# A change to a kernel

A Trainium2 kernel in raw Bass. Each change is traced through the code before it is run; then its result is given, and at the end why.

## The inputs

From the reference program:

~~~python
D_MODEL = 1024
BATCH = 1
SEQ = 256
DEPTH = 2
D_POOL = D_MODEL // 2
POOL_WINDOWS = (2, 4, 8, 16)
N_POOL_GROUPS = len(POOL_WINDOWS)
POOL_GROUP = D_POOL // N_POOL_GROUPS
D_ATTN = D_MODEL // 2
HEAD_DIM = 64
N_HEADS = D_ATTN // HEAD_DIM
DILATED_PATTERNS = ((128, 1), (512, 4), (2048, 16))
Q_BLOCK = 128
D_IN = D_POOL + 3 * D_ATTN
D_FF = 2816
N_EXPERTS = 8
TOP_K = 2
D_FF_EXPERT = 3584
EPS = 1e-6
N_DENSE = (DEPTH + 1) // 2
N_MOE = DEPTH // 2
D_MIX = D_MODEL
N_HEADS_A = 4
N_HEADS_B = 4
N_HEADS_C = D_MIX // HEAD_DIM - N_HEADS_A - N_HEADS_B
ROPE_DIM = HEAD_DIM // 4
ROPE_THETA = 500000.0
MOBA_BLOCK = 256
MOBA_TOPK = 3
DSA_TOPK = 256
IDX_HEADS = 8
IDX_DIM = 64
N_MOD = 9
RMS_EPS = 1e-6
NEG = -1e30
D_IN_2 = sum(SPLIT_SIZES)
_drawn_inputs = setup_inputs
def setup_inputs(seed=0):
    out = dict(first_inputs(seed))
    for name, value in second_inputs(seed + 1).items():
        if name != "x":
            out[name + "_2"] = value
    return out
def setup_inputs(seed=0):
    import zlib
    import numpy as np
    out = dict(_drawn_inputs(seed))
    spreads = {}
    factors = {'b_ada_2': 2.671, 'norm_g_2': 2.771, 'qk_g_2': 8.0, 'out_g_2': 4.263}
    for name, (base, spread) in spreads.items():
        noise = np.random.default_rng([zlib.crc32(name.encode()), seed]).standard_normal(out[name].shape)
        drawn = base * np.exp(spread * noise) if base else spread * noise
        out[name] = __import__('jax').numpy.asarray(drawn.astype(out[name].dtype))
    for name, factor in factors.items():
        out[name] = (out[name] * factor).astype(out[name].dtype)
    return out
~~~

## The kernel

This version passes the check below. Parts that the changes do not touch are left out, as marked.

~~~python
from contextlib import ExitStack
import concourse.bass as bass
import numpy as np
from concourse import mybir
P = 128
T = 256
D = 1024
KB = D // P
TT = T // P
D_FF = 2816
D_FFX = 3584
NE = 8
IDX = 8
NS = 4
TILE = 3072
FB = TILE // KB // P
COLS = FB * P
HD = 64
# ... lines 19 to 26 left out
IN1_F, IN1_V = 4, (384, 128)
IN2_F, IN2_V = 7, (384, 384, 264)
IN1 = IN1_F + len(IN1_V)
IN2 = IN2_F + len(IN2_V)
IN_TILES = ([("f", i) for i in range(IN1_F)] + [("v", i) for i in range(len(IN1_V))],
# ... lines 32 to 36 left out
OUTP = -(-KB // FB)
FF = D_FF // P
FX = D_FFX // P
ADA_PER = 2 * MODB // 4
# ... lines 41 to 50 left out
HEAD_AT = {n: i for i, n in enumerate(HEADS)}
SECOND_AT = {n: i for i, n in enumerate(n for n in HEADS if HEADS[n] in FFN_STAGE)}
CAT_ORDER = (0, 1, 2, 3, 4, 5, 6, 7), (4, 5, 6, 7, 0, 1, 2, 3)
CAT_FIRST = 4, 6
# ... lines 55 to 76 left out
def build(nc, x_in, wstream, astream, crow, wpool, wrouter, vectors, consts, out):
# ... lines 78 to 83 left out
    with ctx:
# ... lines 85 to 94 left out
        a_hi = sb("a_hi", [P, KB, T], fp32r)
        a_lo = sb("a_lo", [P, KB, T], fp32r)
        sq = sb("sq", [P, KB, T])
# ... lines 98 to 101 left out
        vtok = sb("vtok", [P, TT, 1032])
        sm = sb("sm", [P, 4, T])
        st_l = [sq[:, 4 * i:4 * i + 3, :].rearrange("p k t -> p (k t)")[:, j * (T + P):(j + 1) * (T + P)]
                for i in range(2) for j in range(2)]
        sm2 = (sm, sq[:, 4:8, :])
# ... lines 107 to 111 left out
        select = (sb("select0", [P, P]), sq[:, 3, :])
# ... lines 113 to 121 left out
        place = sq[:, :, :].rearrange("p e (t c) -> p e t c", t=TT)
        ada_w = proj[:, 0:ADA_SLOTS * D // T, :].rearrange("p k t -> p (k t)").rearrange(
            "p (s n) -> p s n", s=ADA_SLOTS)
        silu_row = vtok[:, 0, 0:D]
        htok = vtok[:, :, 0:D]
# ... lines 127 to 129 left out
        wd_hi, wd_lo = (a.rearrange("p (b d) t -> p b (d t)", b=2) for a in (a_hi, a_lo))
# ... lines 131 to 136 left out
        both = sb("both", [P, 3 * KB + 1])
# ... lines 138 to 141 left out
        wp = proj[:, 16:20, :].rearrange("p (g h) (i f) -> p (g h i) f", g=4, i=2)
# ... lines 143 to 149 left out
        ps = ctx.enter_context(nc.psum_tensor("ps", [P, 8, 512], fp32))
# ... lines 151 to 164 left out
        consts_loaded = sem("consts_loaded")
# ... lines 166 to 187 left out
        in_ready = sem("in_ready")
        in_copied = sem("in_copied")
        d_ready = sem("d_ready")
        z_ready = sem("z_ready")
# ... lines 192 to 196 left out
        p_ready = sem("p_ready")
# ... lines 198 to 272 left out
            instruction.then_inc(chain[name], 1)
            engine.wait_ge(chain[name], counts[name])
        def chunks_before(f):
            return f * FF - (FF if f > 1 else 0)
        def moe_tile(n):
            return (STARTS[MOE_STAGE] + n) % NS, 16 * ((STARTS[MOE_STAGE] + n) // NS + 1)
        GATHER, SCATTER, TURN = (8, 11), (3, 6), (14, 17, 20, 23)
        UP = 2 * KB * P
        def ffn_loop(n):
            lead = 2 + (n - 3) % NS
            return lead, (n - 1 - lead) // NS
        def in_units(m):
            f, v = (IN1_F * FB, len(IN1_V) * TT) if m < 2 else (IN2_F * FB, len(IN2_V) * TT)
            return f, v
        UNITS_BEFORE = [0]
        for m in range(4):
            UNITS_BEFORE.append(UNITS_BEFORE[-1] + sum(in_units(m)))
        def up_part(c):
            return 2 * c - 1 if c else 0
        def down_part(c, n):
            return 2 * n - 1 if c == n - 1 else 2 * c + 2
        UNITS = []
        for tiles in IN_TILES:
            units = []
            for i, (kind, j) in enumerate(tiles):
# ... lines 298 to 303 stand in the diff
        not_last = {}
        n_ready = 0
        for m in range(4):
            for u in range(sum(in_units(m))):
                n_ready += not unit_tile(m, u)[1]
                not_last[m, u] = n_ready
        def wait_unit(engine, m, u):
            i, last = unit_tile(m, u)
            if last:
                engine.wait_ge(split_used, i + 1)
            else:
                engine.wait_ge(in_ready, not_last[m, u])
        def stick_bank(n):
            return (0, 1, 6, 7)[n % 4]
        def index_bank(i):
            return 4 + (i % 2 if i < 8 else i % 4)
        def head_part(n, half):
            if HEADS[n] in FFN_STAGE:
                return slice(half * D, (half + 1) * D)
            cut = UP if n else TILE // 2
            return slice(half * cut, cut + half * (TILE - cut))
        def norm_at(n):
            return n - (n > 4)
        def head_half(n, k):
            if HEADS[n] not in FFN_STAGE and n:
# ... lines 329 to 332 left out
        for stage in Y_STAGE:
            if stage == MOE_STAGE:
                continue
            for k in range(KB):
                last = k == KB - 1 or (stage not in FFN_STAGE and k % FB == FB - 1)
                done += not last
                Y_COUNT[stage, k] = (last, SPLITS[stage + 1] if stage in FFN_STAGE
                                     else SPLITS[stage] + k // FB + 1) if last else (last, done)
        block = ctx.enter_context(nc.Block())
        @block.sync
        def _(sp):
# ... lines 344 to 349 left out
            for dst, src in ((cst[:, :], consts), (wp[:, :, :], wpool), (wr[:, :, :], wrouter)):
                sp.dma_start(dst, src).then_inc(consts_loaded, 16)
# ... lines 352 to 367 left out
        def _(pool):
# ... lines 369 to 375 left out
            def norm(n):
                for i in range(3):
                    pool.wait_ge(sq_ready, KB * norm_at(n) + 2 * i + 2)
                    nc.gpsimd.tensor_tensor(sq[:, 2 * i, :], sq[:, 2 * i, :], sq[:, 2 * i + 1, :], ALU.add)\
# ... lines 380 to 393 left out
            def windows(m):
                pool.wait_ge(in_copied, UNITS_BEFORE[m] + 4)
                if m == 0:
                    pool.wait_ge(consts_loaded, 16 * 3)
                src = upad
                for i, step in enumerate((1, 2, 4, 8)):
                    dst = win[i % 2]
                    after(pool, "pool", nc.gpsimd.tensor_tensor(
                        dst[:, i:4, 16:16 + T], src[:, i:4, 16:16 + T],
                        src[:, i:4, 16 - step:16 - step + T], ALU.add))
                    after(pool, "pool", nc.gpsimd.tensor_scalar(
                        sq[:, i, 16:T], dst[:, i, 32:16 + T], 0.5 / step, None, ALU.mult))
                    after(pool, "pool", nc.gpsimd.tensor_tensor(
                        sq[:, i, 0:16], dst[:, i, 16:32], C("invcnt")[:, i * 16:(i + 1) * 16], ALU.mult))
                    src = dst
                nc.gpsimd.tensor_tensor(sq[:, 0:4, :], sq[:, 0:4, :], upad[:, :, 16:16 + T],
                                        ALU.subtract).then_inc(d_ready, 1)
            def ropes(m):
                n = len(PAIRS) * (m - 2)
                for i, (b, w) in enumerate(PAIRS):
# ... lines 414 to 460 left out
        def _(act):
            act.wait_ge(x_loaded, 16 * 2)
            act.wait_ge(const_set, 4)
            def head(n, half, unused=True):
# ... lines 465 to 469 left out
                nc.scalar.activation(w_hi[:, q % 2, at], ring[:, STARTS[stage] % NS, at], ACT.Copy)\
                    .then_inc(head_hi, 1)
            def norm(n):
# ... lines 473 to 478 left out
                for k in range(KB):
                    if n:
                        act.wait_ge(x_ready, KB * (n - 1 - (n == 5)) + k + 1)
                    nc.scalar.activation(sq[:, k, :], xT[:, k, :], ACT.Square,
                                         scale=both[:, KB + k:KB + k + 1] if n == 5 else D ** -0.5)\
# ... lines 484 to 503 left out
                elif n >= 5:
                    for k in range(KB):
# ... lines 506 to 510 left out
                        nc.scalar.activation(a_hi[:, k, :], sq[:, k, :], ACT.Identity, bias=shift)\
# ... lines 512 to 522 left out
                    nc.scalar.activation(hT[:, k, :], xT[:, k, :], ACT.Square).then_inc(final_sq, 1)
            def second(n, half):
                stage, at = HEADS[n], slice(half * D, (half + 1) * D)
                r, q = (STARTS[stage] + 1) % NS, (SPLITS[stage] + 1) % 2
                act.wait_ge(split_used, SPLITS[stage])
                act.wait_ge(tile_in[r], 16 * ((STARTS[stage] + 1) // NS + 1))
                return nc.scalar.activation(w_hi[:, q, at], ring[:, r, at], ACT.Copy)
            def split_input(name, src, ready, before):
                for k in range(KB):
                    act.wait_ge(ready, before + k + 1)
                    nc.scalar.activation(a_hi[:, k, :], src[:, k, :], ACT.Copy).then_inc(ah_ready, 1)
            def hi(stage, i, a, b):
                act.wait_ge(tile_in[(STARTS[stage] + i) % NS], 16 * ((STARTS[stage] + i) // NS + 1))
                q = SPLITS[stage] + i
                nc.scalar.activation(w_hi[:, q % 2, a:b], ring[:, (STARTS[stage] + i) % NS, a:b], ACT.Copy)\
                    .then_inc(hi_ready, 1)
            def hi_tile(stage, i):
                if i < STREAM[stage]:
                    for h in range(2):
                        hi_half(stage, i, h)
            def hi_half(stage, i, h):
                q = SPLITS[stage] + i
                if q >= 2:
                    act.wait_ge(split_used, q - 1)
                hi(stage, i, h * TILE // 2, (h + 1) * TILE // 2)
# ... lines 548 to 564 stand in the diff
                            dst, scale = upad[:, at, 16:16 + T], 1.0
# ... lines 566 to 572 stand in the diff
                        elif m >= 2 and i + 2 == STREAM[stage]:
                            hi_tile(stage + 1, 0)
                    if m >= 2:
                        between_units(m, n)
            def between_units(m, n):
                if n == 7:
                    act.wait_ge(in_copied, UNITS_BEFORE[m] + 8)
                    nc.scalar.activation(sq[:, :, :], proj[:, 0:8, :], ACT.Square, scale=HD ** -0.5)\
                        .then_inc(qsq_ready, 1)
                if n == 9:
                    act.wait_ge(qss_ready, m - 1)
                    nc.scalar.activation(norm_s[0:16, 0, :], SS[0:16, 0:T], ACT.Sqrt, bias=vec[0:16, EPS_AT:EPS_AT + 1])\
                        .then_inc(qstd_ready, 1)
                    nc.scalar.preload_act_table_set("natural_log_exp_and_others")
                for i in INDEX_JOBS.get(n, ()):
                    nk, at = P * (i // 8 + 1), 16 * (m - 2) + i
                    act.wait_ge(il_ready, at + 1)
                    if at >= 8:
                        act.wait_ge(ir_used, at - 7)
                    nc.scalar.activation(relu_l[:, i % 8, 0:nk], ps[:, index_bank(i), 0:nk], ACT.Relu)\
                        .then_inc(ir_ready, 1)
            def softmax_units(m, block0, between):
                for i in range(5):
                    if i < 4:
                        u, nk = 4 * m + i, P * (i % 2 + 1)
# ... lines 598 to 603 left out
                    if i > 0:
# ... lines 605 to 608 left out
                        nc.scalar.activation(
                            pT[:, :, 0:tt + 1, :],
                            ps[:, 2:4, :].rearrange("p b (h k t) -> p (b h) k t", h=2, k=TT)[:, :, 0:tt + 1, :],
                            ACT.Copy).then_inc(pt_copied, 1)
# ... lines 613 to 617 left out
                        nc.scalar.activation(
                            cat[:, b:b + 2, tt * P:(tt + 1) * P],
                            ps[:, 4 + u % 2, 0:T].rearrange("p (b t) -> p b t", b=2), ACT.Copy)\
                            .then_inc(o_copied, 1)
                        if tt == 1:
                            act.wait_ge(o_copied, u + 1)
                            if m < 2:
                                squares, scale = (proj[:, 12:14, :] if b == 4 else sq[:, 0:2, :]), 1.0
                            else:
                                squares, scale = cat_sq[:, b:b + 2, :], HD ** -0.5
                            nc.scalar.activation(squares, cat[:, b:b + 2, :], ACT.Square, scale=scale)\
# ... lines 629 to 631 left out
            def first_root(m):
                act.wait_ge(css_ready, 2 * m + 1)
                if m < 2:
                    nc.scalar.activation(proj[:, 14, :], SS[:, 0:T], ACT.Sqrt, scale=1.0 / 512, bias=V("eps"))\
                        .then_inc(cstd_ready, 1)
                else:
                    nc.scalar.activation(sq[0:16, 0, :], SS[0:16, 0:T], ACT.Sqrt, bias=vec[0:16, EPS_AT:EPS_AT + 1])\
                        .then_inc(cstd_ready, 1)
            def second_root(m):
                act.wait_ge(css_ready, 2 * m + 2)
                if m < 2:
                    nc.scalar.activation(proj[:, 15, :], ps[:, 7, 0:T], ACT.Sqrt, scale=1.0 / 512, bias=V("eps"))\
                        .then_inc(cstd_ready, 1)
                else:
                    nc.scalar.activation(sq[0:16, 1, :], SS[0:16, T:2 * T], ACT.Sqrt, bias=vec[0:16, EPS_AT:EPS_AT + 1])\
                        .then_inc(cstd_ready, 1)
            def cat_hi(m, part):
                for p in part:
                    k = CAT_ORDER[m // 2][p]
                    act.wait_ge(cat_ready, KB * m + p + 1)
                    nc.scalar.activation(a_hi[:, k, :], cat[:, k, :], ACT.Copy).then_inc(ah_ready, 1)
            def cat_norm(m):
                cat_hi(m, range(4, CAT_FIRST[m // 2]))
                second_root(m)
                cat_hi(m, range(CAT_FIRST[m // 2], KB))
                if m < 2:
# ... lines 658 to 666 stand in the diff
                                                 ps[:, 6 + j, :].rearrange("p (b t) -> p b t", b=2),
                                                 ACT.Copy).then_inc(z_copied, 1)
                    if i == 1:
                        act.wait_ge(z_copied, 2 * (m + 1))
                        nc.scalar.activation(sq[:, 0:4, :], cat[:, 0:4, :], ACT.Square).then_inc(csq_ready, 1)
                    if i in (1, 2, 3):
                        hi_half(IN_STAGE[m] + 1, (i - 1) // 2, (i - 1) % 2)
                    if i == 4:
                        cat_hi(m, range(4))
                softmax_units(m, 4, between)
                cat_norm(m)
            def mixer2(m):
                in_copies(m)
                for h in range(10):
                    n = 8 * (m - 2) + h
                    if h < 8:
                        act.wait_ge(zt_ready, n + 1)
                        if n >= 4:
                            act.wait_ge(sp_ready, n - 3)
                        z = ps[:, stick_bank(n), 0:T + P]
                        term = st_l[n % 4]
                        after(act, "act", nc.scalar.activation(term, z, ACT.Abs))
                        after(act, "act", nc.scalar.activation(term, term, ACT.Exp, scale=-1.0))
                        nc.scalar.activation(term, term, ACT.Ln, bias=1.0).then_inc(l_ready, 1)
                    if h > 1:
# ... lines 692 to 695 left out
                        nc.scalar.activation(st_d[:, g % 2, 3, :], st_d[:, g % 2, 1, :], ACT.Exp,
                                             scale=-1.0).then_inc(a_exp, 1)
                        if h % 2 and h >= 5:
                            copy_sticks(m, (h - 2) // 2 - 1)
                def between(i):
                    if i == 0:
                        copy_sticks(m, 3)
                        act.wait_ge(co_copied, 4 * (m - 1))
                        nc.scalar.activation(cat_sq[:, 4:8, :], cat[:, 4:8, :], ACT.Square, scale=HD ** -0.5)\
# ... lines 705 to 711 left out
            def copy_sticks(m, pair):
                act.wait_ge(co_ready, 8 * (m - 2) + 2 * pair + 2)
                nc.scalar.activation(cat[:, 4 + pair, :], ps[:, 4 + pair % 2, 0:T], ACT.Copy)\
                    .then_inc(co_copied, 1)
            def ffn(f, n):
                base, stage = chunks_before(f), FFN_STAGE[f]
                q0, i0 = SPLITS[stage], STARTS[stage]
                def chunk(c, r=0, last=False):
                    s, nx = (i0 + c) % NS, (i0 + c + 1) % NS
                    rt_ = 16 // NS
                    if c and not last:
                        act.wait_ge(gu_ready, r + (base + c))
                        act.wait_ge(tile_in[nx], r * rt_ + 16 * ((i0 + c + 1) // NS + 1))
                        nc.scalar.activation(w_hi[:, (q0 + c + 1) % 2, 0:UP], ring[:, nx, 0:UP], ACT.Copy)\
# ... lines 726 to 732 left out
                    nc.scalar.activation(w_hi[:, (q0 + c) % 2, UP:TILE], ring[:, s, UP:TILE], ACT.Copy)\
# ... lines 734 to 745 left out
                for c in range(lead, n - 1):
                    chunk(c)
                    if f == 2 and c == FINAL_AT:
                        act.wait_ge(final_ss, 1)
                        nc.scalar.activation(norm_s[:, 0, :], SS[:, T:2 * T], ACT.Sqrt, scale=1.0 / D, bias=V("eps"))\
                            .then_inc(final_std, 1)
                chunk(n - 1, last=True)
            def up_hi_half(n, r, half):
                s, n_in = moe_tile(n)
                act.wait_ge(tile_in[s], r * (16 * FX // NS) + n_in)
                nc.scalar.activation(up_hi[:, n % 2, half * D:(half + 1) * D], ring[:, s, half * D:(half + 1) * D],
                                     ACT.Copy).then_inc(xup_hi, 1)
            def down_hi(n, r):
                s, n_in = moe_tile(n)
                act.wait_ge(tile_in[s], r * (16 * FX // NS) + n_in)
                nc.scalar.activation(wd_hi[:, n % 2, :], ring[:, s, UP:TILE], ACT.Copy).then_inc(xdown_hi, 1)
# ... lines 762 to 775 left out
            def tokens(n_e, r, half, bank):
                act.wait_ge(xg_ready, r * 2 + (2 * n_e + half + 1))
                nc.scalar.activation(he_hi[:, n_e % 2, 4 * half:4 * half + 4, :],
                                     ps[:, bank, :].rearrange("p (k c) -> p k c", k=4), ACT.Copy)\
                    .then_inc(xg_hi, 1)
            def moe_fast():
                def expert(n_e, r, last=False):
                    for c in range(FX):
# ... lines 784 to 794 left out
                        nc.scalar.activation(hid_hi[:, n % 2, 0:CAP], ps[:, 6, 0:CAP], ACT.Copy)\
# ... lines 796 to 798 left out
                        if n_e and c < 2:
                            act.wait_ge(xdown_done, r * FX + (n_e * FX + 2))
                            nc.scalar.activation(ye[:, c * 512:(c + 1) * 512],
                                                 ps[:, 2 * ((n_e - 1) % 2) + c, :], ACT.Copy).then_inc(ye_ready, 1)
                        for half in range(2):
                            if not last and c == GATHER[half] + 1:
                                tokens(n_e + 1, r, half, 7)
                        if n_e == 0 and c - 1 in TURN:
                            i = TURN.index(c - 1)
                            act.wait_ge(gp_ready, i + 1)
                            nc.scalar.activation(scatter[:, 2 * i:2 * i + 2, :],
                                                 ps[:, 7, :].rearrange("p (e t) -> p e t", e=2),
                                                 ACT.Copy).then_inc(gp_copied, 1)
# ... lines 812 to 816 left out
                for c in range(2):
                    nc.scalar.activation(ye[:, c * 512:(c + 1) * 512], ps[:, 2 * ((NE - 1) % 2) + c, :], ACT.Copy)\
                        .then_inc(ye_ready, 1)
            def moe():
                tokens(0, 0, 0, 6)
                tokens(0, 0, 1, 7)
# ... lines 823 to 836 left out
            for i in range(4):
                act.wait_ge(ht_ready, i + 1)
                nc.scalar.activation(htok[:, i // 2, (i % 2) * 512:(i % 2 + 1) * 512], ps[:, 4 + i % 2, :],
                                     ACT.Copy).then_inc(ht_copied, 1)
# ... lines 841 to 851 left out
        def _(dve):
# ... lines 853 to 860 left out
            def norm(n):
# ... lines 862 to 864 left out
                elif n < 3:
# ... lines 866 to 881 left out
                def scaled(k):
# ... lines 883 to 886 left out
                    else:
                        by = both[:, 2 * KB + k:2 * KB + k + 1] if n == 5 else gs[:, n - 5, k:k + 1]
                        nc.vector.scalar_tensor_tensor(sq[:, k, :], xT[:, k, :], by, norm_s[:, 1, :],
                                                       ALU.mult, ALU.mult).then_inc(normed, 1)
                def rest(k):
                    dve.wait_ge(ah_ready, KB * e + k + 1)
                    if n >= 5:
                        dve.wait_ge(normed, KB * (n - 5) + k + 1)
                        at = s_at(k)
                        nc.vector.scalar_tensor_tensor(
                            a_lo[:, k, :], sq[:, k, :], mod[:, (n - 5) // 3, at:at + 1], a_hi[:, k, :],
                            ALU.add, ALU.subtract).then_inc(as_ready, 1)
                    else:
                        dve.wait_ge(h_ready, KB * n + k + 1)
                        nc.vector.tensor_tensor(a_lo[:, k, :], hT[:, k, :], a_hi[:, k, :],
# ... lines 902 to 979 left out
            def cat_norm(m):
                first = CAT_FIRST[m // 2]
                e = SPLIT_INPUTS.index(f"c{m}")
                def root(g):
# ... lines 984 to 986 left out
                    else:
                        nc.vector.reciprocal(sq[0:16, g, :], sq[0:16, g, :]).then_inc(root_ready, 1)
# ... lines 989 to 998 left out
                def rest(p):
# ... lines 1000 to 1002 left out
                    nc.vector.tensor_tensor(a_lo[:, k, :], cat[:, k, :], a_hi[:, k, :],
                                            ALU.subtract).then_inc(as_ready, 1)
                root(0)
                for p in range(first):
# ... lines 1007 to 1009 left out
                for p in range(first):
                    rest(p)
                root(1)
                scaled(first)
                for p in range(first + 1, KB):
# ... lines 1015 to 1023 left out
            def mixer1(m):
                lo_tiles(IN_STAGE[m], range(2, STREAM[IN_STAGE[m]]))
                dve.wait_ge(consts_loaded, 16 * 3)
# ... lines 1027 to 1029 left out
            def mixer2(m):
# ... lines 1031 to 1052 left out
                def indexed(i):
# ... lines 1054 to 1061 left out
                    nc.vector.scalar_tensor_tensor(select[tt][:, 0:nk], relu_l[:, i % 8, 0:nk],
                                                   vtok[:, tt, i % 8:i % 8 + 1], so_far,
# ... lines 1064 to 1083 left out
                dve.wait_ge(in_copied, UNITS_BEFORE[m] + 17)
# ... lines 1085 to 1254 left out
            def tokens(n_e, r, half, bank):
                dve.wait_ge(xg_hi, r * 2 + (2 * n_e + half + 1))
                at = slice(4 * half, 4 * half + 4)
                nc.vector.tensor_tensor(he_lo[:, n_e % 2, at, :],
                                        ps[:, bank, :].rearrange("p (k c) -> p k c", k=4),
                                        he_hi[:, n_e % 2, at, :], ALU.subtract).then_inc(xg_lo, 1)
            def moe_fast():
# ... lines 1262 to 1268 left out
                def spot(dst, row, _, signal, e, tt):
                    nc.vector.tensor_scalar(dst[:, e, tt, :], C("slots"), rt[:, 1, tt, e:e + 1],
                                            rt[:, row, tt, e:e + 1], ALU.is_equal, ALU.mult).then_inc(signal, 1)
                def add(n_e, r, half, bank):
# ... lines 1273 to 1275 left out
                    nc.vector.tensor_tensor(x4, x4, ps[:, bank:bank + 2, :].rearrange("p b (h t) -> p (b h) t", h=2),
                                            ALU.add).then_inc(ys_added, 1)
                def expert(n_e, r, last=False):
                    for c in range(FX):
# ... lines 1280 to 1293 left out
                        for half in range(2):
                            if n_e and c == SCATTER[half] + 1:
                                add(n_e - 1, r, half, 2 * ((n_e - 1) % 2))
                            if not last and c == GATHER[half] + 1:
                                tokens(n_e + 1, r, half, 7)
# ... lines 1299 to 1310 left out
            def moe():
# ... lines 1312 to 1314 left out
                tokens(0, 0, 0, 6)
                tokens(0, 0, 1, 7)
# ... lines 1317 to 1366 left out
            def modulation(g):
                cols = slice(g * ADA_PER, (g + 1) * ADA_PER)
                dve.wait_ge(ada_used, (g + 1) * ADA_PER)
                after(dve, "dve", nc.vector.tensor_tensor(mod_all[:, cols], mod_all[:, cols],
                                                          V("b_ada", g * ADA_PER, ADA_PER), ALU.add))
                for n in ((0,), (1, 2), (3,), (4, 5))[g]:
                    l, j = divmod(n, 3)
                    scale = mod[:, l, (3 * j + 1) * KB:(3 * j + 2) * KB]
                    nc.vector.scalar_tensor_tensor(gs[:, n, :], scale, 1.0, V("norm_g", n * KB, KB),
# ... lines 1376 to 1412 left out
        def _(pe):
            mm = nc.tensor.matmul
            pe.wait_ge(x_loaded, 16 * 2)
            pe.wait_ge(const_set, 4)
            def mm3(o, stationary, moving, start, stop):
                mm(o, stationary[0], moving[0], start=start, stop=False, skip_group_check=True)
                mm(o, stationary[0], moving[1], start=False, stop=False, skip_group_check=True)
                return mm(o, stationary[1], moving[0], start=False, stop=stop, skip_group_check=True)
            def parts(stage, i, a, b):
                q = (SPLITS[stage] + i) % 2
                return w_hi[:, q, a:b], w_lo[:, q, a:b]
# ... lines 1424 to 1428 left out
            def norm(n):
                for i, k in enumerate((0, 2, 6, 4, 7)):
# ... lines 1431 to 1434 left out
                    ins = mm(SS[:, 0:T], ones[:, :], sq[:, k, :], start=i == 0, stop=i == 4)
                ins.then_inc(ss_ready, 1)
                if n in HEADS:
                    if n == 5:
                        final_sum(0)
                    for _ in range(4 if n == 5 else 8):
                        mm(ps[:, 7, 0:T], ones[:, :], xT[:, 0, :] if n == 0 else C("cos"), start=True, stop=True)
            def final_sum(k0):
                for k in range(k0, k0 + 4):
                    pe.wait_ge(final_sq, k + 1)
                    ins = mm(SS[:, T:2 * T], ones[:, :], hT[:, k, :], start=k == 0, stop=k == KB - 1,
                             skip_group_check=True)
                return ins
            def wait_head(n, k):
                half = head_half(n, k)
                if half is not None:
                    pe.wait_ge(head_lo, 2 * HEAD_AT[n] + half + 1)
                wait_input(f"n{n}", k)
            def wait_h(n, k):
                pe.wait_ge(h_ready, KB * n + k + 1)
            def inproj(m, n):
                u = UNITS_BEFORE[m]
                stage = IN_STAGE[m]
                for b in range(FB):
                    if u + b >= 4:
                        pe.wait_ge(in_copied, u + b - 3)
                for k in range(KB):
                    wait_head(n, k)
                    for b in range(FB):
                        at = k * COLS + b * P
                        ins = mm3(ps[:, (u + b) % 4, 0:T], parts(stage, 0, at, at + P),
                                  (a_hi[:, k, :], a_lo[:, k, :]), k == 0, k == KB - 1)
                        if k == KB - 1:
# ... lines 1468 to 1491 stand in the diff
                    pe.wait_ge(qsq_ready, l + 1)
                    head_sums(qss_ready, sq, range(KB))
                for j in ROPE_JOBS.get(n, ()):
                    b, w = PAIRS[j]
                    i = len(PAIRS) * l + j
                    if b < KB:
                        pe.wait_ge(qk_ready, 8 * l + b + w)
                    else:
                        pe.wait_ge(in_copied, UNITS_BEFORE[m] + b + w)
                    if j == 1:
                        pe.wait_ge(qstd_ready, l + 1)
                    if i >= 2:
                        pe.wait_ge(rope_ready, i - 1)
                    mm(ps[:, 7 - j % 2, 0:w * T], C("rot"), proj[:, b:b + w, :], start=True, stop=True)\
                        .then_inc(rot_ready, 1)
                for p in SPREAD_JOBS.get(n, ()):
                    pe.wait_ge(root_ready, 3 * l + 1)
                    if p >= 2:
                        pe.wait_ge(qk_ready, 8 * l + 2 * p - 2)
                    for b in (2 * p, 2 * p + 1):
                        ins = mm(ps[:, 4 + p % 2, (b % 2) * T:(b % 2 + 1) * T], C("spread")[0:16, b * P:(b + 1) * P],
                                 norm_s[0:16, 1, :], start=True, stop=True)
                    ins.then_inc(spread_ready, 1)
                for i in INDEX_JOBS.get(n, ()):
                    at = 16 * l + i
# ... lines 1517 to 1521 left out
                    elif i == 8:
                        pe.wait_ge(rope_ready, len(PAIRS) * (l + 1))
                        pe.wait_ge(ir_ready, at)
                    elif i >= 12:
                        pe.wait_ge(ir_ready, at - 3)
                    elif 2 <= i < 8:
                        pe.wait_ge(ir_ready, at - 1)
                    mm(ps[:, index_bank(i), 0:P * (tt + 1)], proj[r:r + HD, 8 + j // 2, tt * P:(tt + 1) * P],
                       proj[r:r + HD, 12, 0:P * (tt + 1)], start=True, stop=True).then_inc(il_ready, 1)
            def outproj(m):
# ... lines 1532 to 1535 left out
                for p, k in enumerate(CAT_ORDER[m // 2]):
# ... lines 1537 to 1545 left out
                    for b in range(FB):
                        at = k * COLS + b * P
                        ins = mm3(Y[:, b, :], parts(stage, 0, at, at + P),
                                  (a_hi[:, k, :], a_lo[:, k, :]), p == 0 and b % 2 == 0, p == KB - 1)
# ... lines 1550 to 1553 left out
                for i in range(1, OUTP):
                    for b in range(min(FB, KB - i * FB)):
                        for k in range(KB):
# ... lines 1557 to 1559 left out
                            ins = mm3(Y[:, i * FB + b, :], parts(stage, i, at, at + P),
                                      (a_hi[:, k, :], a_lo[:, k, :]), k == 0, k == KB - 1)
                        ins.then_inc(split_used if Y_COUNT[stage, i * FB + b][0] else y_done, 1)
            def fill(bank, n):
                for _ in range(n):
                    mm(ps[:, bank, 0:T], ones[:, :], C("cos"), start=True, stop=True)
            def scores(u, tt, qb, kb):
                nk = P * (tt + 1)
                if u:
                    pe.wait_ge(s_used, u)
                for h in range(4):
                    r = (h % 2) * HD
                    ins = mm(ps[:, h % 2, (h // 2) * T:(h // 2) * T + nk],
                             proj[r:r + HD, qb + h // 2, tt * P:(tt + 1) * P],
                             proj[r:r + HD, kb + h // 2, 0:nk], start=True, stop=True)
                ins.then_inc(s_ready, 1)
            def turned(u, tt):
                pe.wait_ge(p_ready, u + 1)
                for i in range(4):
                    for kt in range(tt + 1):
                        at = (i % 2) * T + kt * P
                        ins = nc.tensor.transpose(ps[:, 2 + i // 2, at:at + P],
                                                  sm2[u % 2][:, i, kt * P:(kt + 1) * P], C("ident"))
                ins.then_inc(pt_ready, 1)
            def values(u, tt, v0):
                pe.wait_ge(pt_copied, u + 1)
                if u >= 2:
                    pe.wait_ge(o_copied, u - 1)
                for h in range(4):
                    r = (h % 2) * HD
                    for kt in range(tt + 1):
                        ins = mm(ps[r:r + HD, 4 + u % 2, (h // 2) * P:(h // 2 + 1) * P],
                                 vtok[:, kt, v0 + h * HD:v0 + (h + 1) * HD], pT[:, 2 * (h % 2) + h // 2, kt, :],
                                 start=kt == 0, stop=kt == tt)
# ... lines 1594 to 1605 stand in the diff
                        if m >= 2 and u == 0:
                            pe.wait_ge(arg_ready, 8 * (m - 1))
                            pe.wait_ge(co_copied, 4 * (m - 1))
                        if u == 2 and m < 2:
                            pe.wait_ge(o_copied, 4 * m + 1)
                            fill(4, 1)
                        turned(4 * m + u, u % 2)
# ... lines 1613 to 1618 stand in the diff
                            fill(4 + u % 2, 1 if m < 2 and u == 2 else 2)
                        if m >= 2 and u == 3:
                            cat_spread(m, 0)
                        values(4 * m + u, u % 2, (IDX if m >= 2 else 0) + 256 * (u // 2))
            def sums(m, part):
                if m < 2:
                    pe.wait_ge(csq_ready, 3 * m + max(part, 1))
                    if part < 2:
                        ins = column_sums(SS[:, 0:T], sq[:, 2 * part:2 * part + 2, :], part == 0, part == 1)
                    else:
                        ins = column_sums(ps[:, 7, 0:T], proj[:, 12:14, :] if part == 2 else sq[:, 0:2, :],
                                          part == 2, part == 3)
                    if part % 2:
                        ins.then_inc(css_ready, 1)
                elif part < 2:
                    pe.wait_ge(csq_ready, 3 * m + part + 1)
                    head_sums(css_ready, cat_sq, ((4, 5, 6, 7), (0, 1))[part], part == 0, part == 1)
                elif part == 3:
                    pe.wait_ge(csq_ready, 3 * m + 3)
                    head_sums(css_ready, cat_sq, (2, 3), at=T)
            def column_sums(o, squares, start=True, stop=True):
                for b in range(2):
                    ins = mm(o, ones[:, :], squares[:, b, :], start=start and b == 0, stop=stop and b == 1)
                return ins
            def cat_spread(m, g):
                l = m - 2
                pe.wait_ge(root_ready, 3 * l + g + 2)
                for p in ((0, 1, 2, 3, 4, 5), (6, 7))[g]:
                    k = CAT_ORDER[1][p]
                    ins = mm(ps[:, (0, 1, 7, 6)[p // 2], (k % 2) * T:(k % 2 + 1) * T],
                             C("spread")[0:16, k * P:(k + 1) * P], sq[0:16, g, :], start=True, stop=True)
                    if p % 2:
# ... lines 1651 to 1665 stand in the diff
                for i, b in enumerate(blocks):
                    ins = mm(SS[0:16, at:at + T], C("headsel")[:, b * 16:(b + 1) * 16], squares[:, b, :],
                             start=first and i == 0, stop=last and i == len(blocks) - 1,
                             skip_group_check=True)
                if last:
                    ins.then_inc(ready, 1)
            def mixer2(m, n):
                l = m - 2
                inproj(m, n)
                pe.wait_ge(in_copied, UNITS_BEFORE[m + 1])
                pe.wait_ge(rope_ready, len(PAIRS) * (l + 1))
                pe.wait_ge(ir_ready, 16 * (l + 1))
                def logits(h):
                    nn = 8 * l + h
                    r, b = (h % 2) * HD, h // 2
                    if h >= 4:
                        pe.wait_ge(sp_ready, nn - 3)
                    z = ps[:, stick_bank(nn), :]
                    mm(z[:, 0:T], proj[r:r + HD, 17 + b, 0:P], proj[r:r + HD, 13 + b, :],
                       start=True, stop=True)
                    mm(z[:, T:T + P], proj[r:r + HD, 17 + b, P:T], proj[r:r + HD, 13 + b, P:T],
                       start=True, stop=True).then_inc(zt_ready, 1)
                def weigh(h):
                    nn = 8 * l + h
                    r, b = (h % 2) * HD, h // 2
# ... lines 1691 to 1696 left out
                    mm(o[:, 0:T], vtok[:, 0, v0:v0 + HD], st_d[:, nn % 2, 3, 0:T], start=True, stop=False)
                    mm(o[:, P:T], vtok[:, 1, v0:v0 + HD], st_d[:, nn % 2, 3, T:T + P], start=False,
# ... lines 1699 to 1701 left out
                for h in range(10):
# ... lines 1703 to 1705 left out
                    if h == 8:
                        pe.wait_ge(sp_ready, 8 * (l + 1))
                        scores(4 * m, 0, 0, 2)
                    if h < 8:
# ... lines 1710 to 1715 left out
                        mm(a[:, 0:T], C("after"), spm[:, 0:T], start=True, stop=False)
                        mm(a[:, P:T], ones[:, :], spm[:, T:T + P], start=False, stop=True)
                        mm(a[:, T:T + P], C("after"), spm[:, T:T + P], start=True, stop=True)\
# ... lines 1719 to 1723 left out
            def ffn(f, n, norm_n):
                base, stage = chunks_before(f), FFN_STAGE[f]
                q0 = SPLITS[stage]
                def up(c, r=0):
# ... lines 1728 to 1731 left out
                    for k, g in [(k, g) for k in range(KB) for g in range(2)] if c < 2 else \
# ... lines 1733 to 1740 left out
                        ins = mm3(ps[:, 4 + c % 2, g * T:(g + 1) * T], parts(stage, c, at, at + P),
                                  (a_hi[:, k, :], a_lo[:, k, :]), k == 0 and (c > 1 or g == 0), k == KB - 1)
                    ins.then_inc(gu_ready, 1)
                def down(c, r=0):
                    pe.wait_ge(hid_ready, r + (base + c + 1))
                    pe.wait_ge(split_ready, r * 2 + (2 * q0 + down_part(c, n) + 1))
                    for d in range(KB):
                        at = UP + d * P
                        ins = mm3(Y[:, d, :], parts(stage, c, at, at + P),
# ... lines 1750 to 1767 left out
            def router():
                for tt in range(TT):
                    for k in range(KB):
                        if tt == 0:
                            wait_h(3, k)
                        ins = mm(ps[:, 6, tt * NE:(tt + 1) * NE], hT[:, k, tt * P:(tt + 1) * P],
# ... lines 1774 to 1786 left out
                mm(ps[:, 7, 0:NE], before, m0, start=True, stop=True)
                mm(ps[:, 7, NE:2 * NE], before, m1, start=True, stop=False)
                mm(ps[:, 7, NE:2 * NE], ones[:, :], m0, start=False, stop=True)
                mm(ps[:, 7, 2 * NE:3 * NE], ones[:, :], m0, start=True, stop=False)
                mm(ps[:, 7, 2 * NE:3 * NE], ones[:, :], m1, start=False, stop=True).then_inc(pos_ready, 1)
                pe.wait_ge(ht_copied, 4)
            def moe_wide():
                t0 = STARTS[MOE_STAGE]
                def up(j, c, n_in):
# ... lines 1796 to 1799 left out
                    for g in range(2):
                        for k in range(KB):
                            ins = mm(ps[:, 4 + b, g * T:(g + 1) * T], w[:, k, g, :], hT[:, k, :],
                                     start=k == 0, stop=k == KB - 1)
                    ins.then_inc(gu_wide, 1)
                def down(j, c, first=False):
# ... lines 1806 to 1808 left out
                    for d in range(KB):
                        ins = mm(Y[:, d, :], w[:, d, :], hid[:, b, :], start=first and d % 2 == 0,
                                 stop=False, skip_group_check=True)
                    ins.then_inc(tile_used, 1)
                with nc.tensor.Fori(0, NE) as e:
                    pe.wait_ge(diag_wide, e + 1)
                    for tt in range(TT):
                        ins = mm(ps[:, 6, tt * P:(tt + 1) * P], ones[:, :], diag[:, tt * P:(tt + 1) * P],
# ... lines 1817 to 1821 left out
                    for c in range(NS):
                        up(c, *at(c))
                        if c:
                            down(c - 1, at(c - 1)[0], first=c == 1)
# ... lines 1826 to 1831 left out
            def gather(n_e, r, half, bank):
                for k in range(4 * half, 4 * half + 4):
                    for tt in range(TT):
                        moving = (place[:, n_e, tt, :] if isinstance(r, int) else
                                  place[:, bass.ds(r + n_e, 1), tt, :].rearrange("p a c -> p (a c)"))
                        ins = mm(ps[:, bank, (k % 4) * CAP:(k % 4 + 1) * CAP],
                                 htok[:, tt, k * P:(k + 1) * P], moving, start=tt == 0, stop=tt == TT - 1)
                ins.then_inc(xg_ready, 1)
            def moe_fast():
# ... lines 1841 to 1844 left out
                def up(n, r, first=False):
                    b, n_e = n % 2, n // FX
                    pe.wait_ge(xmul_ready, r * FX + (n + 1))
                    for k in range(KB):
# ... lines 1849 to 1852 left out
                        if k == 4 and not first:
                            turn(n - 1, r)
                        at = slice(k * T, (k + 1) * T)
                        ins = mm3(ps[:, 4 + b, 0:T], (he_hi[:, n_e % 2, k, :], he_lo[:, n_e % 2, k, :]),
                                  (up_hi[:, b, at], up_lo[:, b, at]), k == 0, k == KB - 1)
                    ins.then_inc(xup_done, 1)
                def down(n, r):
                    b, c, bank = n % 2, n % FX, 2 * (n // FX % 2)
                    pe.wait_ge(xhid_lo, r * FX + (n + 3))
                    pe.wait_ge(tile_used, r * FX + (STARTS[MOE_STAGE] + n + 1))
                    for i, (h, w) in enumerate(((hid_hi, wd_hi), (hid_hi, wd_lo), (hid_lo, wd_hi))):
                        for half in range(2):
                            ins = mm(ps[:, bank + half, :], h[:, b, 0:CAP], w[:, b, half * D // 2:(half + 1) * D // 2],
                                     start=c == 0 and i == 0, stop=c == FX - 1 and i == 2, skip_group_check=True)
                    ins.then_inc(xdown_done, 1)
                def scatter_half(n_e, r, half, bank):
                    for d in range(4 * half, 4 * half + 4):
                        moving = (scatter[:, n_e, :] if isinstance(r, int) else
                                  scatter[:, bass.ds(r + n_e, 1), :].rearrange("p a t -> p (a t)"))
                        ins = mm(ps[:, bank + d % 4 // 2, (d % 2) * T:(d % 2 + 1) * T], ye[:, d * P:(d + 1) * P],
                                 moving, start=d % 2 == 0, stop=True, skip_group_check=True)
                    ins.then_inc(ys_ready, 1)
                def expert(n_e, r, last=False):
                    for c in range(FX):
# ... lines 1877 to 1884 left out
                        for half in range(2):
# ... lines 1886 to 1892 left out
                            if not last and c == GATHER[half]:
                                if half:
                                    pe.wait_ge(xg_lo, r * 2 + (2 * n_e + 3))
                                elif n_e == 0:
                                    pe.wait_ge(place_ready, 2 * TT)
                                elif n_e == 1:
# ... lines 1899 to 1913 left out
                up(0, 0, first=True)
# ... lines 1915 to 1962 left out
        at, w = CONST[name]
# ... lines 1964 to 1981 left out
    for tt in range(TT):
# ... lines 1983 to 2004 left out
def kernel(**inputs):
# ... lines 2006 to 2009 left out
    at = 0
# ... lines 2011 to 2052 left out
    args = {k: nc.dram_tensor(k, v.shape, mybir.dt.float32, kind="ExternalInput").ap()
            for k, v in host.items()}
    out = nc.dram_tensor("out", (P, KB, T), mybir.dt.float32, kind="ExternalOutput").ap()
# ... lines 2056 to 2059 left out
~~~

## The check

Each version is built for the chip and then run in the instruction-level simulator with its race detector on. The run must end, and the outputs must be finite and agree with the reference within bounds. A version can fail by a data race, a semaphore race, a deadlock, NaN or inf, wrong values, a read of memory that it has not written, or a refusal by the build. The simulator fills memory that was never written with NaN and refuses most reads of bytes that still belong to an earlier tile.

## Change 1, to the kernel above

~~~diff
--- before.py
+++ after.py
@@ -298,6 +298,8 @@
                 n = FB if kind == "f" else TT
                 units += [(i, kind, FB * j + b if kind == "f" else (j, b), b == n - 1) for b in range(n)]
             UNITS.append(units)
+        def unit_bank(m, n):
+            return n - 10 if m < 2 and n >= IN1_F * FB else (UNITS_BEFORE[m] + n) % 4
         def unit_tile(m, u):
             i, _, _, last = UNITS[m // 2][u]
             return SPLITS[IN_STAGE[m]] + i, last
@@ -548,17 +550,17 @@
             def hi_outproj(stage):
                 for i in range(2, OUTP):
                     hi_tile(stage, i)
-            def in_copies(m):
-                if m < 2:
+            def in_copies(m, first=0, end=None):
+                if m < 2 and not first:
                     nc.scalar.preload_act_table_set("natural_log_exp_and_others")
                 stage = IN_STAGE[m]
-                for n, (i, kind, at, last) in enumerate(UNITS[m // 2]):
-                    u = UNITS_BEFORE[m] + n
+                for n, (i, kind, at, last) in list(enumerate(UNITS[m // 2]))[first:end]:
+                    bank = unit_bank(m, n)
                     wait_unit(act, m, n)
                     if kind == "v":
                         cols, (v, tt) = IN_COLS[m // 2], at
                         a, b = sum(cols[:v]), sum(cols[:v + 1])
-                        nc.scalar.activation(vtok[:, tt, a:b], ps[:, u % 4, 0:b - a], ACT.Copy)\
+                        nc.scalar.activation(vtok[:, tt, a:b], ps[:, bank, 0:b - a], ACT.Copy)\
                             .then_inc(in_copied, 1)
                     else:
                         if m < 2 and at < 4:
@@ -566,7 +568,7 @@
                         else:
                             isq = (4 <= at < 8) if m < 2 else (13 <= at < 17)
                             dst, scale = proj[:, at, :], (HD ** -0.5 if isq else 1.0)
-                        nc.scalar.activation(dst, ps[:, u % 4, 0:T], ACT.Copy, scale=scale).then_inc(in_copied, 1)
+                        nc.scalar.activation(dst, ps[:, bank, 0:T], ACT.Copy, scale=scale).then_inc(in_copied, 1)
                     if last:
                         if i + 2 < STREAM[stage]:
                             hi_tile(stage, i + 2)
@@ -658,9 +660,10 @@
                     hi_half(IN_STAGE[m] + 1, 1, 1)
                 hi_outproj(IN_STAGE[m] + 1)
             def mixer1(m):
-                in_copies(m)
+                in_copies(m, end=14)
                 def between(i):
                     if i == 0:
+                        in_copies(m, first=14)
                         for j in range(2):
                             act.wait_ge(z_ready, 2 * m + j + 1)
                             nc.scalar.activation(cat[:, 2 * j:2 * j + 2, :],
@@ -1468,24 +1471,40 @@
                             ins.then_inc(split_used if b == FB - 1 else in_ready, 1)
                 for n, (i, kind, at, last) in enumerate(UNITS[m // 2]):
                     if i:
-                        u = UNITS_BEFORE[m] + n
-                        pe.wait_ge(in_copied, max(u - 3, 1))
+                        u, bank = UNITS_BEFORE[m] + n, unit_bank(m, n)
+                        pe.wait_ge(in_copied, UNITS_BEFORE[m] + min(n - 1, 12) if m < 2 and kind == "v" else max(u - 3, 1))
                         b = (at - FB * (at // FB)) if kind == "f" else at[1]
                         for k in range(KB):
                             if b == 0:
                                 wait_half(stage, i, k)
                             if kind == "f":
                                 a = k * COLS + b * P
-                                ins = mm3(ps[:, u % 4, 0:T], parts(stage, i, a, a + P),
+                                ins = mm3(ps[:, bank, 0:T], parts(stage, i, a, a + P),
                                           (a_hi[:, k, :], a_lo[:, k, :]), k == 0, k == KB - 1)
                             else:
                                 cols = IN_COLS[m // 2][at[0]]
                                 tokens = slice(b * P, (b + 1) * P)
-                                ins = mm3(ps[:, u % 4, 0:cols], (a_hi[:, k, tokens], a_lo[:, k, tokens]),
+                                ins = mm3(ps[:, bank, 0:cols], (a_hi[:, k, tokens], a_lo[:, k, tokens]),
                                           parts(stage, i, k * COLS, k * COLS + cols), k == 0, k == KB - 1)
                         ins.then_inc(split_used if last else in_ready, 1)
                     if m >= 2:
                         between_units(m, n)
+                    elif n >= 12:
+                        early_scores(m, n)
+            def early_scores(m, n):
+                if n == 12:
+                    pe.wait_ge(consts_loaded, 16 * 3)
+                    pe.wait_ge(in_copied, UNITS_BEFORE[m] + 12)
+                    scores(4 * m, 0, 4, 8)
+                if n == 13:
+                    scores(4 * m + 1, 1, 4, 8)
+                if n == 14:
+                    pe.wait_ge(d_ready, m + 1)
+                    for g in range(4):
+                        ins = mm(ps[:, 6 + g // 2, (g % 2) * T:(g % 2 + 1) * T], wp[:, 4 * m + g, :],
+                                 sq[:, g, :], start=True, stop=True)
+                        if g % 2:
+                            ins.then_inc(z_ready, 1)
             def between_units(m, n):
                 l = m - 2
                 if n == 8:
@@ -1594,12 +1613,12 @@
                 ins.then_inc(o_ready, 1)
             def attend(m, q0, k0):
                 step = 4 if m >= 2 else 2
-                for u in range(-1, 4):
+                for u in range(-1 if m >= 2 else 0, 4):
                     if u < 2:
                         v = u + 2
                         scores(4 * m + v, v % 2, q0 + step * (v // 2), k0 + step * (v // 2))
-                        if u < 1:
-                            if m >= 2 and u < 0:
+                        if m >= 2 and u < 1:
+                            if u < 0:
                                 pe.wait_ge(co_copied, 4 * (m - 2) + 3)
                             fill(4, 2)
                     if u >= 0:
@@ -1613,6 +1632,8 @@
                         if u:
                             sums(m, u - 1)
                         if u == 0:
+                            if m < 2:
+                                pe.wait_ge(in_copied, UNITS_BEFORE[m + 1])
                             fill(4, 1)
                         if u >= 2:
                             pe.wait_ge(o_copied, 4 * m + u - 1)
@@ -1651,15 +1672,6 @@
                         ins.then_inc(spread_ready, 1)
             def mixer1(m, n):
                 inproj(m, n)
-                pe.wait_ge(in_copied, UNITS_BEFORE[m + 1])
-                pe.wait_ge(consts_loaded, 16 * 3)
-                scores(4 * m, 0, 4, 8)
-                pe.wait_ge(d_ready, m + 1)
-                for g in range(4):
-                    ins = mm(ps[:, 6 + g // 2, (g % 2) * T:(g % 2 + 1) * T], wp[:, 4 * m + g, :],
-                             sq[:, g, :], start=True, stop=True)
-                    if g % 2:
-                        ins.then_inc(z_ready, 1)
                 attend(m, 4, 8)
                 outproj(m)
             def head_sums(ready, squares, blocks, first=True, last=True, at=0):
~~~

### Trace

1. Hunks in order.
   - `unit_bank(m, n)` is new. It selects the PSUM bank of an input-projection unit.
   - ACT `in_copies` gains `first` and `end`, and reads from `unit_bank`.
   - ACT `mixer1` copies units 0..13 first. Units 14 and 15 move into `between(0)`.
   - PE `inproj` uses `unit_bank`, has a new `in_copied` wait for v units, and calls `early_scores` (banks 0, 1, 6, 7; `s_used`, `d_ready`, `z_ready`).
   - `attend` starts at u=0 for m<2, without the two early fills. An `in_copied` wait is added before `fill(4, 1)`.
   - PE `mixer1` loses its waits, `scores(4*m)` and the z matmuls.

2. Unit numbers. FB = 3072/8/128 = 3. For m<2 the f units are 12 (n=0..11) and the v units are 2·2 = 4 (n=12..15), so UNITS_BEFORE is 0, 16, 32. Units 0..11 use banks n%4, which puts 8, 9, 10, 11 in banks 0, 1, 2, 3. Units 12..15 use `n - 10`, banks 2, 3, 4, 5. For m>=2 the formula is the old `u % 4`.

3. Are banks reused too early in `inproj`? The conditional parses as `(UNITS_BEFORE[m] + min(n - 1, 12)) if ... else ...`. Unit 12 (bank 2) waits U+11, so unit 10 is copied. Unit 13 (bank 3) waits U+12, so unit 11 is copied. Units 14 and 15 wait U+12 and go to banks 4 and 5. A middle trip, n=7 in m=1, has u=23 and waits 20, which covers unit 19 in bank 3. The counts hold.

4. Who used banks 4 and 5 before? For m=1 a preceding ffn puts gate/up results there. Its `down` waits `hid_ready`, which follows the reading of those results, and the norm comes after. For m=0 the visible users of banks 4 and 5 all come later. Setup lines for modulation are left out; the visible modulation reads `proj` and `vtok`.

5. Early scores at n=12. They write banks 0 and 1, whose last units were 8 and 9. `pe.wait_ge(in_copied, UNITS_BEFORE[m] + 12)` covers both, and also `proj` blocks 4..11, since f unit n goes to block n. The constants wait moved along with it. Scores for m=1 additionally wait `s_used` 4. Operands are fp32 SBUF into PSUM as before, at most 256 columns each.

6. Scores at n=13: `scores(4*m + 1, ...)` waits `s_used >= 4m+1`. Can this deadlock? ACT must reach the softmax after `in_copies(m, end=14)`. Its last wait is for unit 13, which is last of tile 4, so `split_used` SPLITS+5. PE increments that after unit 13's matmuls and before the blocking scores. The `hi_tile(stage, 5)` issued after unit 11 needs `split_used` SPLITS+4, already given by unit 11. At i=4, `i + 2 < STREAM` is 6 < 6, so nothing follows. The DVE runs `lo_tiles` up to tile 5, which needs that hi part only.

7. Then ACT meets `between(0)`: unit 14 by `in_ready`, unit 15 by `split_used` SPLITS+6, then `z_ready`. PE supplies these only after passing `s_used >= 4m+1`. The increment of `s_used` and the `between` call are both in omitted lines. `between(i)` is called also with i=4, so outside `if i < 4`; the printed layout leaves room for it only after the part that starts unit i, or later. With unit 0's score reading ahead of `between(0)`, or on the DVE, no cycle forms. No printed line shows otherwise.

8. z at n=14: `d_ready` m+1 comes from Pool `windows`, which waits only `in_copied` U+4 and constants. Those are met long before. `sq[:, 0:4, :]` stays unwritten until ACT squares `cat` in `between(1)`, after `z_copied`. Softmax unit 1 now may start earlier and writes `sq[:, 4:8, :]`. `windows` does not touch those blocks, and norm's PE reads of `sq` precede all units. Bank 6 had the norm's sums, consumed before `a_hi` could exist; bank 7 had only PE's own fills from the norm.

9. Removed waits: `in_copied` U+16 stood before all of `attend`. What needed it?
   - Banks 2 and 3: `turned(4*m)` writes them before the new `in_copied` wait. Units 12 and 13 are read there by ACT. The transposes wait `p_ready`, which needs the softmax of unit 0, and ACT reaches its softmax work only after both copies. The Trainium skill's PSUM page calls ScalarE's queue strict FIFO. The link from ACT's exponentials to `p_ready` is in omitted lines, but normalised probabilities cannot precede them.
   - Banks 4 and 5: `fill(4, 1)` and `values` come after `pe.wait_ge(in_copied, UNITS_BEFORE[m + 1])`, so units 14 and 15 are out.
   - `vtok`: unit 0 reads columns 0..255 and unit 2 reads 256..511. All v copies precede the first `values` through that same wait.

10. Do the last waits form a loop? At u=0 PE first does `scores(4m+2)`, waiting `s_used` 4m+2. That needs unit 1's scores to be read; even if that came after `between(0)`, PE has already issued what `between(0)` needs (units 14, 15, z). Then `in_copied` U+16 is met by `between(0)` itself, which precedes i=1 on ACT. It closes.

11. Score count: 4m and 4m+1 come early, then u=0 gives 4m+2 and u=1 gives 4m+3. Each is issued once, in order, each but the very first (m=0) behind its `s_used`. For m>=2, `range(-1, 4)` and `if m >= 2 and u < 1` reproduce the old branch, with the `co_copied` wait at u=-1.

12. Collisions during overlap: softmax reads banks 0 and 1 while PE writes 3, 4, 5, 6, 7. ACT copies bank 2 while PE writes 0 and 1 or 3. Scores 4m+1 touch 0 and 1 only after `s_used`. The skill's PSUM page demands guarding by bank and quadrant, and no unguarded pair appears here.

13. Semaphore counts: `in_copied` still rises 16 per m, in order. `first` and `end` split [0:14] and [14:] without overlap, and `preload_act_table_set` runs only when `first` is 0. `in_ready` and `split_used` keep their PE order. `z_ready` is 2 per m. The next projection, m=1 with u=16, waits 13, 14, 15, all satisfied. Omitted DVE lines in `mixer1` could hold an `in_copied` wait for the whole projection, but the verdict is not built on that.

14. Weighing: no printed line gives a failure. The riskiest access is `turned(4*m)` into banks 2 and 3 with no direct `in_copied` wait, closed by `pe.wait_ge(p_ready, u + 1)` plus ACT's order. Next is the cycle through `s_used` at n=13, which does not form with unit 0's score reading ahead of `between(0)`, or on the DVE. The forecast is that the version passes, with a deadlock in omitted lines as the main residual risk.

Verdict before the run: it passes the check (chance of passing: 80 in 100).

### Result

The version passed the check. It also gave the right result on a Trainium2 chip.

## Why change 1 passed

A near version failed with a data race:

~~~text
PsumBankConflict: PSUM bank conflict (core 0): PE WRITE(ps) and the earlier Activation READ(ps) both use PSUM bank 2, partitions 0-31, and nothing orders them: the earlier instruction is Activation instruction #48 and engine PE is only synchronized with Activation instructions through #47.
Prior Instruction I-645 : ACT Activation wait:S[in_ready]>=10 out=[dt.float32@vtok_set+384:[[2064, 128], [1, 128]]] in=[dt.float32@ps_set+1024:[[4096, 128], [1, 128]], 0, 1, 0] func=ActivationFunctionType.Copy  update:S[in_copied]++1
[cut]
~~~

From that version to this one:

~~~diff
--- before.py
+++ after.py
@@ -300,5 +300,5 @@
             UNITS.append(units)
         def unit_bank(m, n):
-            return 2 + n % 2 if m < 2 and n >= IN1_F * FB else (UNITS_BEFORE[m] + n) % 4
+            return n - 10 if m < 2 and n >= IN1_F * FB else (UNITS_BEFORE[m] + n) % 4
         def unit_tile(m, u):
             i, _, _, last = UNITS[m // 2][u]
@@ -1473,5 +1473,5 @@
                     if i:
                         u, bank = UNITS_BEFORE[m] + n, unit_bank(m, n)
-                        pe.wait_ge(in_copied, u - 1 if m < 2 and kind == "v" else max(u - 3, 1))
+                        pe.wait_ge(in_copied, UNITS_BEFORE[m] + min(n - 1, 12) if m < 2 and kind == "v" else max(u - 3, 1))
                         b = (at - FB * (at // FB)) if kind == "f" else at[1]
                         for k in range(KB):
@@ -1633,4 +1633,6 @@
                             sums(m, u - 1)
                         if u == 0:
+                            if m < 2:
+                                pe.wait_ge(in_copied, UNITS_BEFORE[m + 1])
                             fill(4, 1)
                         if u >= 2:
@@ -1639,6 +1641,4 @@
                         if m >= 2 and u == 3:
                             cat_spread(m, 0)
-                        if m < 2 and u == 0:
-                            pe.wait_ge(in_copied, UNITS_BEFORE[m + 1])
                         values(4 * m + u, u % 2, (IDX if m >= 2 else 0) + 256 * (u // 2))
             def sums(m, part):
~~~

The fragile point is PSUM reuse around the two v units that ACT copies late. `in_copies(m, first=14)` sits in `between(0)`, so those reads can still be pending when PE runs `turned(4 * m + u, u % 2)` at u=0, which writes banks 2 and 3. `n - 10` puts units 14 and 15 in banks 4 and 5, so those transposes touch only banks of units 12 and 13, copied before ACT's softmax work.

The near version used `2 + n % 2`, so unit 14 had bank 2. The message fits it: `ps_set+1024` is bank 2 at 512 fp32 per bank, `vtok_set+384` with 128 columns is v=1, tt=0, and `in_ready` >= 10 is 8 f units plus units 12 and 14. PE was synchronized only through #47 and the copy is #48. The PE write is likely `turned(0, 0)`; the message does not name it. The near version waited for all copies only after `turned` and `fill(4, 1)`.

With bank 4 in use, `fill(4, 1)` becomes the next writer, so `pe.wait_ge(in_copied, UNITS_BEFORE[m + 1])` now stands before it. The rule, from the message and the Trainium skill's PSUM page, is that two engines on one bank and quadrant must be ordered.

The trace in hindsight. The forecast was right. Step 9 decided it: units 12 and 13 are finished before `turned`, units 14 and 15 before `fill(4, 1)`. Step 14 named the same riskiest access, and the near version raced on bank 2.

Step 13 is false as worded: "`in_copied` still rises 16 per m" holds for m<2; for m>=2 it is 7·3 + 3·2 = 27. Its "`z_ready` is 2 per m" also holds only for m<2. Neither affects the split copies. Step 4's "the visible modulation reads `proj` and `vtok`" is not borne out either: the printed `modulation(g)` works on `mod_all`, `mod`, `gs` and vectors, while the aliases `ada_w` and `silu_row` point into `proj` and `vtok`. Whether the modulation's left-out lines use any PSUM bank is not printed.

Steps 7 and 10 placed `between(0)` from left-out lines, step 9 took the `p_ready` chain from them, and step 8 the norm's use of bank 6. The pass settles the feared cycle through `s_used` and those orders for this build.

To carry over. When PSUM evacuations are moved later on ACT, list each PE write issued before the wait that covers them, transposes and filler matmuls included, and check that none uses the banks still being read.
